# Hybrid retention and mLSTM layer with a Winograd-product feed-forward block

A Trainium2 kernel in Tile, and a series of changes to it. Each change is traced through the code, then its result is given.

The kernel runs four retention heads, then four mLSTM heads, over 1024 prompt tokens and 64 sample tokens, and follows them with the mLSTM gates, an output projection and a feed-forward block whose up and down products use Strassen–Winograd block sums. Dense products run on TensorE with each fp32 operand split into a high and a low part, while VectorE and ScalarE evacuate PSUM and GpSimd prepares weight sums. The buffer `tab` first holds the rotary tables `rot` and the constants reached through `rc`. Once the retention heads are done, the generator `weight_sums`, advanced one step per chunk group of the mLSTM heads, reuses `tab` as three slices in which it forms the sums S1 to S4 and stores them to the DRAM tile `sd`, where `weight_prep` reads them later. Semaphore waits come from tracked reads and writes of each tile in the order in which the code issues them.

## The inputs

The reference program's inputs, by name, type and shape:

~~~text
x_prompt: float32 [1, 1024, 1024]
x_sample: float32 [8, 8, 1024]
state_ret: float32 [1, 8, 4, 128, 128]
state_mlstm_C: float32 [1, 8, 4, 128, 128]
state_mlstm_n: float32 [1, 8, 4, 128]
state_mlstm_m: float32 [1, 8, 4]
cache_ffn_conv: float32 [1, 8, 2, 5632]
pre_mix_gain: float32 [1, 1024]
w_in: float32 [1, 1024, 4104]
b_gates: float32 [1, 8]
ret_head_gain: float32 [1, 512]
mlstm_head_gain: float32 [1, 512]
w_out: float32 [1, 1024, 1024]
post_mix_gain: float32 [1, 1024]
pre_ffn_gain: float32 [1, 1024]
w_up: float32 [1, 1024, 5632]
conv_w: float32 [1, 3, 5632]
conv_b: float32 [1, 5632]
w_down: float32 [1, 2816, 1024]
post_ffn_gain: float32 [1, 1024]
~~~

## The kernel

This version passes the check below. Parts that the changes do not touch are left out, as marked.

~~~python
import math
from contextlib import ExitStack, nullcontext
import numpy as np
import concourse.bass as bass
import concourse.tile as tile
from concourse import mybir
from concourse._compat import with_exitstack
F32 = mybir.dt.float32
F32R = mybir.dt.float32r
BF16 = mybir.dt.bfloat16
AF = mybir.ActivationFunctionType
ALU = mybir.AluOpType
P = 128
D = 1024
KT = D // P
LP = 1024
NB = 8
LS = 8
TS = NB * LS
T = LP + TS
CH = 128
NCH = LP // CH
Q = T // 4
BLK = tuple((Q * i, Q) for i in range(4))
PAST = 8192
NH = 4
DFF = 2816
JT = DFF // P
EPS = 1e-6
NEG = -1e30
SCALE = P ** -0.5
KH = JT // 2
HB = 2 * Q
PLAIN = 2
LG = [math.log1p(-(2.0 ** (-5 - h))) for h in range(NH)]
V_PREMIX, V_POSTMIX, V_PREFFN, V_POSTFFN, V_HEAD = 0, 8, 16, 24, 32
V_CW, V_CB, V_BG = 40, 40 + 132, 40 + 176
V_N = V_BG + 2
C_ID, C_BLK, C_RM, C_RMS = 0, 128, 136, 136 + 512
C_ZE, C_XI, C_XI2 = C_RMS + 256, C_RMS + 264, C_RMS + 300
C_N = C_XI2 + 36
X_NEG, X_NEGS, X_SEL = 0, 128, 192
X_N = 192 + 1024
def _tables():
# ... lines 45 to 72 left out
    pos = np.concatenate([np.arange(LP), np.tile(PAST + np.arange(LS), NB)]).astype(np.float32)
# ... lines 74 to 81 left out
def hybrid_layer_kernel(ctx: ExitStack, tc: tile.TileContext, a: dict, o: dict):
    nc = tc.nc
    PSUM = bass.MemoryType.PSUM
    pool = lambda name, **k: ctx.enter_context(tc.tile_pool(name=name, **k))
    def log_exp_tables(after=None):
        with tc.issue_after(after.ins) if after else nullcontext():
            nc.scalar.preload_act_table_set("natural_log_exp_and_others")
# ... lines 89 to 94 left out
    def slot(i, name, dt=F32R):
        return (bigp if i < 8 else fp).tile([P, 4, 2 * Q], dt, tag=f"x{i}", bufs=1, name=name)
    def quadrants(name, th):
        return [tuple(slot(4 * th + 2 * kh + i, f"{name}{'hl'[i]}_{th}{kh}") for i in range(2)) for kh in range(2)]
    def qcols(b):
        return slice(Q * (b % 2), Q * (b % 2) + Q)
    def flat(name, i, **k):
        t = bigp.tile([P, KT * Q], F32, tag=f"f{i}", name=f"{name}{i}")
        return t.rearrange("p (k n) -> p k n", **k) if k else t
    def bank(p, cols, name, rows=P, dt=F32):
        t = p.tile([P, 512], dt, tag="bank", name=name)
        return t[:rows, :cols]
    def stage_w(src, name):
        st = wp.tile([P, 2 * HB], F32, tag="wst", name=f"st_{name}")[:, :D]
        nc.sync.dma_start(st, src)
        return st
    def split_w(st, name, p=None, tag="w"):
        p = p or wp
        hi = p.tile([P, D], F32R, tag=tag + "hi", name=f"wh_{name}")
        lo = p.tile([P, D], F32R, tag=tag + "lo", name=f"wl_{name}")
        return split_to(st, hi, lo)
    def split_to(x, hi, lo, eng=nc.vector, after=None):
        act, dve = after or (None, None)
        with tc.issue_after(act.ins) if act else nullcontext():
            nc.scalar.activation(hi, x, AF.Copy)
        with tc.issue_after(dve.ins) if dve and eng is nc.vector else nullcontext():
            eng.tensor_tensor(lo, x, hi.bitcast(F32), ALU.subtract)
        return hi, lo
    def load_w(src, name, p=None, tag="w"):
        return split_w(stage_w(src, name), name, p, tag)
    def dense(ps, w, x, b):
        hi, lo = w
        for k in range(KT):
            ws = slice(k * P, (k + 1) * P)
            xh, xl = (t[:, k % 4, qcols(b)] for t in x[b // 2][k // 4])
            nc.tensor.matmul(ps, hi[:, ws], xh, start=k == 0, stop=False)
            nc.tensor.matmul(ps, hi[:, ws], xl, start=False, stop=False)
            nc.tensor.matmul(ps, lo[:, ws], xh, start=False, stop=k == KT - 1)
    def rstd_small(out, v, w, name, shape):
        l = w.tile(shape, F32, tag="rs_l", name=f"l_{name}")
        nc.scalar.activation(l, v, AF.Ln)
        r = w.tile(shape, F32, tag="rs_r", name=f"r_{name}")
        last["exp"] = nc.scalar.activation(r, l, AF.Exp, scale=-0.5)
        t = w.tile(shape, F32, tag="rs_t", name=f"t_{name}")
        nc.scalar.activation(t, r, AF.Square)
        nc.vector.scalar_tensor_tensor(t, t, -0.5, v, ALU.mult, ALU.mult)
        nc.vector.scalar_tensor_tensor(out, t, 1.5, r, ALU.add, ALU.mult)
    vec = cp.tile([P, V_N], F32, name="vec")
    ones = cp.tile([P, P], F32, name="ones")
    nc.gpsimd.memset(ones, 1.0)
    eps = cp.tile([P, 1], F32, name="eps")
    nc.gpsimd.memset(eps, EPS)
    def rstd_block(ssq, out, l, r, name, after=None):
        n = out.shape[1]
        ps = bank(psB, n, f"ssqb_{name}")
        with tc.issue_after(after.ins) if after else nullcontext():
            for i, x in enumerate(ssq if type(ssq) is list else [ssq]):
                nc.tensor.matmul(ps, ones, x, start=i == 0, stop=type(ssq) is not list or i == len(ssq) - 1)
        nc.vector.tensor_scalar(out, ps, 1.0 / D, EPS, ALU.mult, ALU.add)
        nc.scalar.activation(l, ps, AF.Ln, scale=1.0 / D, bias=eps)
# ... lines 155 to 158 left out
    def gain_split(x, gain, ops, b):
        for k in range(KT):
            g = vec[:, gain + k:gain + k + 1]
            hi, lo = (t[:, k % 4, qcols(b)] for t in ops[k // 4])
            nc.scalar.activation(hi, x[:, k, :], AF.Copy, scale=g)
            nc.vector.scalar_tensor_tensor(lo, x[:, k, :], g, hi.bitcast(F32), ALU.mult, ALU.subtract)
    def square_sum(x, acc, sq):
        for k in range(KT):
            o_ = sq[k % 2] if k else acc
            if k:
                nc.gpsimd.tensor_tensor(o_, x[:, k, :], x[:, k, :], ALU.mult)
            else:
                nc.scalar.activation(o_, x[:, k, :], AF.Square)
            if k:
                nc.vector.tensor_tensor(acc, acc, o_, ALU.add)
    def xcols(b):
        o0, n = BLK[b]
        return a["x"][:, KT * o0:KT * (o0 + n)].rearrange("p (k n) -> p k n", k=KT)
    mixctx = ExitStack()
    psA = mixctx.enter_context(tc.tile_pool(name="psA", bufs=2, space=PSUM))
    psB = mixctx.enter_context(tc.tile_pool(name="psB", bufs=6, space=PSUM))
    mpool = lambda name, **k: mixctx.enter_context(tc.tile_pool(name=name, **k))
    mp = mpool("mp", bufs=1)
    cst = mp.tile([P, C_RM], F32, name="cst")
    tab = mp.tile([P, 3 * D], F32, name="tab")
    rc = lambda c, n, rows=P: tab[:rows, 2 * T + c - C_RM:2 * T + c - C_RM + n]
    rb = mp.tile([P, T], F32, name="rb")
    ident = cst[:, C_ID:C_ID + P]
    tokp = mpool("tokp", bufs=5)
    m2 = mpool("m2", bufs=2)
    def tok(name, rows=P, dt=F32):
        return tokp.tile([P, T], dt, tag="tok", name=name)[:rows, :]
    h = []
    xs = [flat("x", b, k=KT) for b in range(4)]
    rot = [tab[:, i * T:(i + 1) * T] for i in range(2)]
    nc.sync.dma_start(vec, a["vec"])
    first = (2 * NH, 2 * NH + 1)
    staged = [stage_w(a["wi"][first[0]], f"in{first[0]}")]
    for b in range(4):
        xb = xs[b]
        for k in range(0, KT, 2):
            nc.sync.dma_start(xb[:, k:k + 2, :], xcols(b)[:, k:k + 2, :])
        if b == 0:
            staged.append(stage_w(a["wi"][first[1]], f"in{first[1]}"))
        if b == 1:
            for i in range(2):
                nc.sync.dma_start(rot[i], a["rot"][:, i * T:(i + 1) * T])
    nc.sync.dma_start(cst, a["cst"][:, :C_RM])
    nc.sync.dma_start(rc(C_RM, C_N - C_RM), a["cst"][:, C_RM:])
    nts = []
    wv = [split_w(st, f"in{i}") for st, i in zip(staged, first)]
    sums = [m2.tile([P, NB, 129], F32, tag=t, bufs=1, name=f"sums_{t}").rearrange("p s v -> p (s v)") for t in ("vx", "sb")]
    sqs = [m2.tile([P, Q], F32, tag="sw", name=f"sq{i}") for i in range(2)]
# ... lines 212 to 218 left out
    rcol = mp.tile([P, 9], F32, name="rcol")
    def pre_norm(b):
        o0, n = BLK[b]
        rstd_block(nts[b], rb[:, o0:o0 + n], *(sums[1][:, i * Q:(i + 1) * Q] for i in (1, 2)), f"pm{b}")
        for i in range(2):
            nc.vector.tensor_tensor(rot[i][:, o0:o0 + n], rot[i][:, o0:o0 + n], rb[:, o0:o0 + n], ALU.mult)
    def token_norms():
        ps = bank(psB, 9, "rcol")
        for c in range(9):
            m = CH if c < 8 else TS
            nc.tensor.matmul(ps[:m, c:c + 1], rb[:, c * CH:c * CH + m], ident[:, 0:1], start=True, stop=True)
        nc.vector.tensor_copy(rcol[:, :8], ps[:, :8])
        nc.vector.tensor_copy(rcol[:TS, 8:9], ps[:TS, 8:9])
    idb = mp.tile([P, P], BF16, name="idb")
    negb = mp.tile([P, P], BF16, name="negb")
    vts = [mp.tile([P, 2, 129], F32, name=f"vts{i}") for i in range(3)]
    negsb = mp.tile([P, TS], BF16, name="negsb")
    qx = mp.tile([P, NB * (TS + LS)], F32, name="qx")
    nc.gpsimd.memset(qx, 0.0)
    qown = qx.rearrange("p (s t) -> p s t", s=NB)[:, :, :LS]
    sel = mp.tile([100, 2, NH, P], F32R, name="sel")
    gates = []
    def gate_proj():
        xst = m2.tile([P, X_SEL], F32, tag="vx", bufs=1, name="xst")
        nc.sync.dma_start(xst, a["cx"][:, :X_SEL])
        xsel = m2.tile([P, X_N - X_SEL], F32, tag="sb", bufs=1, name="xsel")
        nc.sync.dma_start(xsel, a["cx"][:, X_SEL:])
        nc.vector.tensor_copy(idb, ident)
        nc.vector.tensor_copy(negb, xst[:, X_NEG:X_NEG + P])
        for t in vts:
            nc.gpsimd.memset(t[:, :, P:P + 1], 1.0)
        nc.vector.tensor_copy(negsb, xst[:, X_NEGS:X_NEGS + TS])
        nc.scalar.activation(sel, xsel[:100, :].rearrange("p (j h c) -> p j h c", j=2, h=NH), AF.Copy)
        fg = tok("fg", NH)
        ig = yT[3][:NH, 0, :]
        gates.extend([fg, ig])
        st = stage_w(a["wg"], "gates").rearrange("p (k c) -> p k c", k=KT)
        w = wp.tile([P, D], F32R, tag="whi", name="w_gates").rearrange("p (k c) -> p k c", k=KT)
        split_to(st[:, :, :64], w[:, :, :64], w[:, :, 64:])
        for b in range(4):
            o0, n = BLK[b]
            ps = bank(psA, n, f"gates{b}")
            for k in range(KT):
                for i, x in enumerate(h[b // 2][k // 4]):
                    nc.tensor.matmul(ps, w[:, k, :], x[:, k % 4, qcols(b)], start=k == i == 0,
                                     stop=k == KT - 1 and i == 1)
            gs = m2.tile([P, Q], F32, tag="sw", name=f"gs{b}")[:64, :n]
            nc.scalar.activation(gs, ps[64:, :], AF.Copy)
            nc.vector.tensor_tensor(gs, gs, ps[:64, :], ALU.add)
            nc.vector.tensor_tensor(fg[:, o0:o0 + n], gs[0:NH, :], rb[0:NH, o0:o0 + n], ALU.mult)
            nc.vector.tensor_tensor(ig[:, o0:o0 + n], gs[32:32 + NH, :], rb[32:32 + NH, o0:o0 + n], ALU.mult)
        nc.scalar.activation(fg, fg, AF.Identity, bias=vec[0:NH, V_BG:V_BG + 1])
        nc.scalar.activation(ig, ig, AF.Identity, bias=vec[0:NH, V_BG + 1:V_BG + 2])
    uihl = mp.tile([100, T], F32R, name="uihl")
    cols = mp.tile([P, 9, 3 * NH], F32, name="cols")
    small = mp.tile([NH, 4, 16], F32, name="small")
    mst, mend, uend = small[:, 0, :], small[:, 1, :], small[:, 2, :]
    def chunked(r):
        return (r[:, :LP].rearrange("p (c n) -> p c n", c=NCH), r[:, LP:].rearrange("p (c n) -> p c n", c=NB))
    def put_rows(j, r):
        p0 = 64 * j
        nc.scalar.activation(uihl[p0:p0 + NH, :], r, AF.Copy)
        nc.vector.tensor_tensor(uihl[p0 + 32:p0 + 32 + NH, :], r, uihl[p0:p0 + NH, :].bitcast(F32), ALU.subtract)
    def gate_rows():
        fg, ig = gates
        stk = yT[2][:68, 0, :]
        nc.gpsimd.memset(stk, 0.0)
        e = stk[0:NH, :]
        nc.scalar.activation(e, fg, AF.Abs)
        nc.scalar.activation(e, e, AF.Exp, scale=-1.0)
        w1 = yT[2][:NH, 1, :]
        nc.vector.tensor_scalar(w1, e, 1.0, None, ALU.add)
        yield
        nc.vector.scalar_tensor_tensor(e, w1, -1.0, e, ALU.add, ALU.subtract)
        yield
        nc.scalar.activation(w1, w1, AF.Ln)
        rw = yT[3][:NH, 1, :]
        nc.scalar.activation(rw, w1, AF.Exp, scale=-1.0)
        nc.vector.tensor_tensor(e, e, rw, ALU.mult)
        yield
        nc.vector.tensor_tensor(w1, w1, e, ALU.subtract)
        yield
        lf = fg
        nc.vector.scalar_tensor_tensor(lf, fg, 0.0, w1, ALU.min, ALU.subtract)
        yield
        rst = e
        nc.gpsimd.memset(rst, 1.0)
        rp, rs_ = chunked(rst)
        nc.gpsimd.memset(rp[:, :, 0:1], 0.0)
        nc.gpsimd.memset(rs_[:, :, 0:1], 0.0)
        bb = w1
        nc.vector.tensor_tensor_scan(bb, rst, lf, 0.0, ALU.mult, ALU.add)
        yield
        nc.vector.memset(mst[:, 0:1], NEG)
        yield
        nc.sync.dma_start(mst[:, 8:16], a["m0"])
        mm = rw
        nc.vector.tensor_tensor_scan(mm[:, :LP], lf[:, :LP], ig[:, :LP], NEG, ALU.add, ALU.max)
        yield
        for s in range(NB):
            sl = slice(LP + s * LS, LP + (s + 1) * LS)
            nc.vector.tensor_tensor_scan(mm[:, sl], lf[:, sl], ig[:, sl], mst[:, 8 + s:9 + s], ALU.add, ALU.max)
        nc.scalar.activation(stk[0:NH, :], mm, AF.Exp, scale=-1.0)
        for (src, i0) in zip(chunked(mm), (0, 8)):
            nc.vector.tensor_copy(mend[:, i0:i0 + 8], src[:, :, src.shape[2] - 1])
        nc.vector.tensor_copy(mst[:, 1:8], mend[:, 0:7])
        yield
        nc.sync.dma_start(o["m"], mend)
        u = mm
        nc.vector.tensor_tensor(u, bb, mm, ALU.subtract)
        yield
        aa = bb
        nc.vector.tensor_tensor(aa, ig, bb, ALU.subtract)
        yield
        nc.scalar.activation(stk[64:64 + NH, :], aa, AF.Copy)
        nc.gpsimd.memset(uihl.bitcast(F32), 0.0)
# ... lines 335 to 353 left out
    yT = []
    def proj(*jobs, mid=None, done=None, banks=lambda i, b: psA):
        ws = [j[2] if len(j) > 2 else load_w(a["wi"][j[0]], f"in{j[0]}") for j in jobs]
        for b in range(4):
            pss = []
            for i, (w, j) in enumerate(zip(ws, jobs)):
                pss.append(bank(banks(i, b), BLK[b][1], f"in{j[0]}_{b}"))
                dense(pss[-1], w, h, b)
            if mid:
                mid(b)
            for ps, j in zip(pss, jobs):
                j[1](b, ps)
            if done:
                done(b)
    def evac_copy(t):
        def f(b, ps):
            o0, n = BLK[b]
            nc.scalar.activation(t[:, o0:o0 + n], ps, AF.Copy)
        return f
    def evac_norm(t, scale):
        def f(b, ps):
            o0, n = BLK[b]
            nc.vector.scalar_tensor_tensor(t[:, o0:o0 + n], ps, scale, rb[:, o0:o0 + n], ALU.mult, ALU.mult)
        return f
    def evac_rot(t, name):
        def f(b, ps):
            o0, n = BLK[b]
            sw = m2.tile([P, Q], F32, tag="sw", name=f"sw_{name}{b}")[:, :n]
            nc.scalar.activation(sw[0:64, :], ps[64:128, :], AF.Copy)
            nc.scalar.activation(sw[64:128, :], ps[0:64, :], AF.Copy)
            nc.vector.tensor_tensor(t[:, o0:o0 + n], ps, rot[0][:, o0:o0 + n], ALU.mult)
            nc.vector.tensor_tensor(sw, sw, rot[1][:, o0:o0 + n], ALU.mult)
            nc.vector.tensor_tensor(t[:, o0:o0 + n], t[:, o0:o0 + n], sw, ALU.add)
        return f
    def csl(c):
        return slice(c * CH, c * CH + (CH if c < 8 else TS))
    def rows_of(c):
        return CH if c < 8 else TS
    def early_gate(hid):
        def f(b, ps):
            o0, n = BLK[b]
            z = m2.tile([P, Q], F32, tag="sw", name=f"z_{hid}{b}")[:, :n]
            y = yT[hid // 2][:, hid % 2, o0:o0 + n]
            nc.vector.tensor_tensor(z, ps, rb[:, o0:o0 + n], ALU.mult)
            last["sigmoid"] = nc.scalar.activation(y, z, AF.Sigmoid)
            nc.vector.tensor_tensor(y, y, z, ALU.mult)
        return f
    def late_gate(hid):
        z = tok(f"z_{hid}")
        def f(b, ps):
            o0, n = BLK[b]
            zb = z[:, o0:o0 + n]
            y = yT[hid // 2][:, hid % 2, o0:o0 + n]
            nc.vector.tensor_tensor(zb, ps, rb[:, o0:o0 + n], ALU.mult)
            with tc.issue_after(last["exp"].ins):
                last["sigmoid"] = nc.scalar.activation(zb, zb, AF.Sigmoid)
            nc.vector.tensor_tensor(y, y, zb, ALU.mult)
        return f
    EARLY = (0, 1, 2, 3)
    early = []
    def mix_head(hd, ml):
        nm = ("m" if ml else "r") + str(hd)
        hid = hd + (NH if ml else 0)
        W = 129 if ml else P
        if hid == 0:
            vs = [tok(f"v_r{i}") for i in range(2)]
            proj(*((i, evac_copy(t), w) for i, t, w in zip(first, vs, wv)))
            early.extend(vs)
        v = early.pop(0) if early else tok(f"v_{nm}")
        q, k = tok(f"q_{nm}"), tok(f"k_{nm}")
        if ml:
            proj((16 + hd, evac_norm(q, 1.0)))
            proj((20 + hd, evac_norm(k, SCALE)))
            proj((24 + hd, evac_copy(v)))
        else:
            eq, ek = evac_rot(q, f"q{nm}"), evac_rot(k, f"k{nm}")
            if hd == 0:
                proj((0, eq), mid=pre_norm, banks=lambda i, b: psB)
                proj((NH, ek))
            else:
                proj((hd, eq))
                proj((NH + hd, ek))
            if hd == 0:
                token_norms()
                yT.extend(flat("yT", i, k=2) for i in range(4))
            if hd > 1:
                proj((2 * NH + hd, evac_copy(v)))
            if hd == 0:
                for i in range(NH):
                    proj((12 + i, early_gate(i)))
                log_exp_tables(last["sigmoid"])
        sb = m2.tile([P, NB, 129], F32, tag="sb", bufs=1, name=f"sb_{nm}")
        nc.sync.dma_start(sb[:, :, :P], a["sc" if ml else "sr"][hd].rearrange("p (s v) -> p s v", s=NB))
        if ml:
            nc.sync.dma_start(sb[:, :, P], a["sn"][hd])
        dec = m2.tile([P, 16], F32, tag="dec", name=f"dec_{nm}")
        def front(cs):
            c0, L, n = cs[0], len(cs), rows_of(cs[0])
            nmc = f"{nm}{c0}"
            px = bank(psB, 512, f"x_{nmc}").rearrange("p (j i n) -> p j i n", j=2, i=2)
            for i, c in enumerate(cs):
                nc.tensor.transpose(px[:n, 0, i, :], k[:, csl(c)], ident)
                nc.tensor.transpose(px[:n, 1, i, :], v[:, csl(c)], ident)
            kz = m2.tile([P, 2, P], F32, tag="kz", name=f"kz_{nmc}")
            if ml:
                nc.vector.tensor_tensor(kz[:n, :L], px[:n, 0, :L, :],
                                        cols[:n, c0:c0 + L, NH + hd].unsqueeze(2).broadcast_to([n, L, P]), ALU.mult)
            else:
                zc = C_ZE + hd + (0 if c0 < 8 else NH)
                nc.vector.tensor_scalar(kz[:n, :L], px[:n, 0, :L, :], rc(zc, 1, n), None, ALU.mult)
            vt = vts[0]
            vts.append(vts.pop(0))
            for i, c in enumerate(cs):
                nc.scalar.activation(vt[:n, i, :P], px[:n, 1, i, :], AF.Copy, scale=rcol[:n, c:c + 1])
            qs = None
            if ml:
                pb = bank(psB, 512, f"w_{nmc}").rearrange("p (j i n) -> p j i n", j=2, i=2)
                cs_ = slice(c0 * CH, c0 * CH + L * n)
                flat2 = lambda j: pb[:, j].rearrange("p i n -> p (i n)")[:, :L * n]
                ins = nc.tensor.matmul(flat2(1), sel[:, 1, hd, :], uihl[:, cs_], start=True, stop=True)
                with tc.issue_after(ins.ins):
                    nc.tensor.matmul(flat2(0), sel[:, 0, hd, :], uihl[:, cs_], start=True, stop=False)
                wt = m2.tile([P, 2, P], F32, tag="wt", name=f"wt_{nmc}")
                for i, c in enumerate(cs):
                    nc.tensor.matmul(pb[:, 0, i, :n], idb, negb if c < 8 else negsb, start=False, stop=i == L - 1)
                for i, c in enumerate(cs):
                    nc.scalar.activation(wt[:n, i, :n], pb[:n, 0, i, :n], AF.Exp,
                                         bias=cols[:n, c, 2 * NH + hd:2 * NH + hd + 1])
                if c0 < 8:
                    nc.vector.tensor_copy(dec[:, c0:c0 + L], pb[:, 1, :, n - 1])
                else:
                    nc.vector.tensor_copy(dec[:, 8:16],
                                          flat2(1).rearrange("p (s l) -> p s l", s=NB)[:, :, LS - 1])
                qs = m2.tile([P, 2, P], F32, tag="qs", name=f"qs_{nmc}")
                qv = q[:, c0 * CH:c0 * CH + L * n].rearrange("p (i n) -> p i n", i=L)
                nc.vector.tensor_tensor(qs[:, :L, :n], qv, pb[:, 1, :L, :n], ALU.mult)
                mk = wt[:n, :L, :n]
            else:
                m = rc(C_RM + hd * P, P) if c0 < 8 else rc(C_RMS + hd * TS, TS, TS)
                mk = m.unsqueeze(1).broadcast_to([n, L, n])
            ps = bank(psB, 2 * P, f"s_{nmc}").rearrange("p (i n) -> p i n", i=2)[:n, :L, :n]
            for i, c in enumerate(cs):
                nc.tensor.matmul(ps[:, i, :], k[:, csl(c)], q[:, csl(c)], start=True, stop=True)
            pt = m2.tile([P, 2, P], F32, tag="pt", name=f"pt_{nmc}")
            nc.vector.tensor_tensor(pt[:n, :L, :n], ps, mk, ALU.mult)
            return kz, vt, qs, pt
        def stats(on, po, i0, L, n, mv, name):
            nc.scalar.activation(on[:n, i0:i0 + L, :W], po, AF.Copy)
            for i in range(i0, i0 + L):
                st = m2.tile([P, 6], F32, tag="bn", name=f"bn_{name}{i}")
                nc.vector.bn_stats(st[:n], on[:n, i, :P])
                nc.vector.bn_aggr(mv[:n, i, :], st[:n])
        def finish(on, mv, c0, L, name):
            n = rows_of(c0)
            sh = [n, L]
            small = lambda tag: m2.tile([P, 4], F32, tag=tag, name=f"{tag}_{name}")[:n, :L]
# ... lines 510 to 524 left out
            nc.vector.tensor_tensor(A, A, rd, ALU.mult)
            ps = bank(psB, L * n, f"yt_{name}")
            for i in range(L):
                nc.vector.tensor_scalar(on[:n, i, :P], on[:n, i, :P], mv[:n, i, 0:1], A[:, i:i + 1],
                                        ALU.subtract, ALU.mult)
                nc.tensor.transpose(ps[:, i * n:(i + 1) * n], on[:n, i, :P], ident[:n, :n])
            y = yT[hid // 2][:, hid % 2, c0 * CH:c0 * CH + L * n]
            gain = vec[:, V_HEAD + hid:V_HEAD + hid + 1]
            if hid in EARLY:
                nc.vector.scalar_tensor_tensor(y, ps, gain, y, ALU.mult, ALU.mult)
            else:
                nc.scalar.activation(y, ps, AF.Copy, scale=gain)
        def sample(kz, vt, qs, pt):
            qv = qs[:, 0, :TS] if ml else q[:, LP:]
            nc.vector.tensor_copy(qown, qv.rearrange("p (s l) -> p s l", s=NB))
            po = bank(psB, W, f"o_{nm}8", rows=TS)
            nc.tensor.matmul(po, pt[:TS, 0, :TS], vt[:TS, 0, :W], start=True, stop=False)
            for i in range(NB):
                nc.tensor.matmul(po, qx[:, i * TS:(i + 1) * TS], sb[:, i, :W], start=False, stop=i == NB - 1)
            on = m2.tile([P, 4, 129], F32, tag="on", bufs=3, name=f"on_{nm}s")
            mv = m2.tile([P, 4, 2], F32, tag="mv", bufs=3, name=f"mv_{nm}s")
            stats(on, po.unsqueeze(1), 0, 1, TS, mv, f"{nm}s")
            vx = m2.tile([TS, NB, 129], F32, tag="vx", bufs=1, name=f"vx_{nm}")[:, :, :W]
            e = nc.vector if hid > 2 else nc.gpsimd
            e.tensor_tensor(vx, vt[:TS, 0, :W].unsqueeze(1).broadcast_to([TS, NB, W]),
                            cst[:TS, C_BLK:C_BLK + NB].unsqueeze(2).broadcast_to([TS, NB, W]), ALU.mult)
            if ml:
                e.tensor_tensor(sb, sb, dec[:, 8:16].unsqueeze(2).broadcast_to([P, NB, W]), ALU.mult)
            step = 3 if ml else 4
            for j in range(0, NB, step):
                m = min(step, NB - j)
                up = bank(psB, m * W, f"us_{nm}{j}").rearrange("p (s v) -> p s v", s=m)
                nc.tensor.matmul(up, kz[:TS, 0, :], vx[:, j:j + m, :], start=True, stop=True)
                sj = sb[:, j:j + m, :W]
                if ml:
                    nc.vector.tensor_tensor(sj, sj, up, ALU.add)
                else:
                    nc.vector.scalar_tensor_tensor(sj, sj, math.exp(LS * LG[hd]), up, ALU.mult, ALU.add)
            nc.sync.dma_start(o["cs" if ml else "ss"][hd].rearrange("p (s v) -> p s v", s=NB), sb[:, :, :P])
            if ml:
                nc.sync.dma_start(o["ns"][hd], sb[:, :, P])
            return lambda: finish(on, mv, 8, 1, f"{nm}s")
        S = None
        g = math.exp(CH * LG[hd])
        group = {}
        def pair_of(c0, kz, vt, qs, pt):
            nonlocal S
            if c0 % 4 == 0:
                group["on"] = m2.tile([P, 4, 129], F32, tag="on", bufs=3, name=f"on_{nm}{c0}")
                group["mv"] = m2.tile([P, 4, 2], F32, tag="mv", bufs=3, name=f"mv_{nm}{c0}")
# ... lines 575 to 580 left out
            for i in range(2):
                c = c0 + i
                with tc.issue_after(prev.ins) if prev else nullcontext():
                    prev = nc.tensor.matmul(po[:, i, :], pt[:, i, :], vt[:, i, :W], start=True, stop=c == 0)
                    if c:
                        prev = nc.tensor.matmul(po[:, i, :], qs[:, i, :] if ml else q[:, csl(c)], S,
                                                start=False, stop=True)
                S2 = m2.tile([P, 129], F32, tag="S", bufs=3, name=f"S_{nm}{c}")[:, :W]
                if c == 0:
                    nc.vector.tensor_copy(S2, pu[:, i, :])
                else:
                    nc.vector.scalar_tensor_tensor(S2, S, dec[:, c:c + 1] if ml else g, pu[:, i, :],
                                                   ALU.mult, ALU.add)
                S = S2
# ... lines 595 to 599 left out
        ready = front(order[0])
        for i, cs in enumerate(order):
            cur, ready = ready, front(order[i + 1]) if i + 1 < len(order) else None
            done = sample(*cur) if cs == [8] else pair_of(cs[0], *cur)
            if todo:
                todo()
            todo = done
            next(rows, None)
        nc.sync.dma_start(o["cp" if ml else "sp"][hd], S)
        todo()
    sd = dr.tile([JT, P, 4, D // 2], F32, name="sd")
    def weight_sums():
        parts = [(j, c) for j in range(PLAIN, JT) for c in range(2)]
        cols = lambda c: slice(c * 256, c * 256 + 256)
        held = []
        def queued(f, *args):
            with tc.issue_after(last["sums"].ins) if "sums" in last else nullcontext():
                last["sums"] = f(*args)
        def fetch(i):
            if i < len(parts):
                j, c = parts[i]
                g = tab[:, i % 3 * D:(i % 3 + 1) * D].rearrange("p (b n) -> p b n", b=4)
                for q in range(2):
                    queued(nc.gpsimd.dma_start, g[:, q::2, :], a["wu"][j, q].rearrange("p (b n) -> p b n", b=2)[:, :, cols(c)])
                held.append(g)
        fetch(0)
        fetch(1)
        for i, (j, c) in enumerate(parts):
            g = held.pop(0)
            a11, a22, a12, a21 = (g[:, i, :] for i in range(4))
            for o_, x, y, op in ((a21, a11, a21, ALU.subtract), (a22, a22, a21, ALU.subtract),
                                 (a11, a22, a11, ALU.add), (a12, a12, a22, ALU.subtract)):
                queued(nc.gpsimd.tensor_tensor, o_, x, y, op)
            queued(nc.gpsimd.dma_start, sd[j][:, :, cols(c)], g)
            fetch(i + 2)
            if c:
                yield
    rows = iter(())
    for hd in range(NH):
        mix_head(hd, False)
        if hd == 0:
            gate_proj()
            rows = gate_rows()
    for _ in rows:
        pass
    rows = weight_sums()
    for hd in range(NH):
        mix_head(hd, True)
    for _ in rows:
        pass
    mx = []
    def mix_split(b):
        if b % 2 == 0:
            mx.append(quadrants("m", b // 2))
        o0, n = BLK[b]
        for k in range(0, KT, 2):
            hi, lo = (t[:, k % 4:k % 4 + 2, qcols(b)] for t in mx[b // 2][k // 4])
            x = yT[k // 2][:, :, o0:o0 + n]
            nc.scalar.activation(hi, x, AF.Copy)
            nc.vector.tensor_tensor(lo, x, hi.bitcast(F32), ALU.subtract)
    proj((28, late_gate(4)))
    proj((29, late_gate(5)))
    proj((30, late_gate(6)), (31, late_gate(7)), done=mix_split)
    log_exp_tables(last["sigmoid"])
    mixctx.close()
    psA = psB = pool("psF", bufs=8, space=PSUM)
    x1d = dr.tile([P, KT * T], F32, name="x1d")
    bd = dr.tile([KH, P, 7 * HB], F32, name="bd")
    BD = {n: i * HB for i, n in enumerate(("B11", "B21", "B22", "T1", "T3", "T4", "T2"))}
    def x1cols(b):
        o0, n = BLK[b]
        return x1d[:, KT * o0:KT * (o0 + n)].rearrange("p (k n) -> p k n", k=KT)
    UW = 2 + LP + 10 * NB
    CW = UW - 2
    fp = pool("fp", bufs=2)
    ttile = lambda name: fp.tile([P, 3 * Q], F32, tag="t", name=name)
    utile = lambda name, i, dt=F32: fp.tile([P, UW], dt, tag="Ux"[i % 2], name=name)
    wtag = [0]
    def wtile():
        wtag[0] += 1
        return (wp, "w") if wtag[0] % 4 in (1, 2) else (fp, "d")
    mo = [[flat("mo", 2 * kh + th, k=4) for th in range(2)] for kh in range(2)]
    quarter = lambda kh, b: mo[kh][b // 2][:, :, qcols(b)]
    wo = []
    def load_wo():
        m = len(wo)
        if m in (4, 6):
            wx.extend(slot(m + 4 + i, f"wo{'hl'[i]}{m}").rearrange("p k n -> p (k n)") for i in range(2))
# ... lines 688 to 715 left out
        def first():
            for kh in range(2):
                x = slot(6 + kh, f"xr{kh}_{b}", F32).rearrange("p k n -> p (k n)") if b == 3 else utile(f"xr{kh}_{b}", 1)
                x = x[:, :4 * Q].rearrange("p (k n) -> p k n", k=4)
                nc.sync.dma_start(x, xcols(b)[:, 4 * kh:4 * kh + 4, :])
                xr.append(x)
            st["r"] = t[1]
            rstd_block(t[0], t[1], t[2], t[0], f"po{b}", last.get("fill"))
        def residual(kh):
            m = quarter(kh, b)
            nc.vector.tensor_tensor(m, m, st["r"].unsqueeze(1).broadcast_to([P, 4, Q]), ALU.mult)
            (nc.gpsimd if kh and b == 3 else nc.vector).tensor_tensor(m, m, xr[kh], ALU.add)
            nc.scalar.activation(xr[kh], m, AF.Square)
            nc.sync.dma_start(x1cols(b)[:, 4 * kh:4 * kh + 4, :], m)
            nc.vector.tensor_tensor(xr[kh][:, :2], xr[kh][:, :2], xr[kh][:, 2:], ALU.add)
# ... lines 731 to 739 left out
    X = {}
    def split(name, i, x, eng=nc.vector):
        split_to(x, *(t[:, :, qcols(i)] for t in X[name]), eng, (last["sq"], last["acc"]))
    def operands(name, s0):
        X[name] = [slot(s0 + i, f"{name}{'hl'[i]}") for i in range(2)]
    def combine(i, eng):
        q = {(kh, th): mo[kh][th][:, :, qcols(i)] for kh in range(2) for th in range(2)}
        eng.tensor_tensor(q[0, 0], q[0, 1], q[0, 0], ALU.subtract)
        nc.gpsimd.tensor_tensor(q[0, 1], q[1, 1], q[0, 1], ALU.subtract)
        eng.tensor_tensor(q[1, 1], q[1, 1], q[0, 0], ALU.subtract)
        nc.gpsimd.tensor_tensor(q[1, 0], q[1, 0], q[1, 1], ALU.subtract)
    def first_half(i):
        for kh, name in enumerate(("B1", "B2")):
            if i == 0:
                operands(name, 2 * kh)
            split(name, i, mo[kh][0][:, :, qcols(i)])
    def second_half(i):
        for kh, name in enumerate(("B4", "B3")):
            if i == 0:
                operands(name, 10 - 2 * kh)
            split(name, i, mo[kh][1][:, :, qcols(i)])
# ... lines 761 to 766 left out
    cache = fp.tile([P, 2 * JT, 9, 2], F32, bufs=1, name="cache")
    nc.sync.dma_start(cache, a["cache"].rearrange("p (j s t) -> p j s t", j=2 * JT, s=9))
    seq = lambda v: v.rearrange("p (s t) -> p s t", s=NB)
    def weight_prep(j):
        plain = j < PLAIN
        ws = {}
        def parts(i, x, *names):
            p, tag = wtile()
            n = len(names) * D // 2
            hi = p.tile([P, D], F32R, tag=tag + "hi", name=f"wh_up{j}_{i}")[:, :n]
            lo = p.tile([P, D], F32R, tag=tag + "lo", name=f"wl_up{j}_{i}")[:, :n]
            split_to(x, hi, lo, nc.vector, (last["sq"], last["acc"]) if i in (1, 2) else None)
            for c, name in enumerate(names):
                cols = slice(c * D // 2, (c + 1) * D // 2)
                ws[name] = hi[:, cols], lo[:, cols]
        parts(0, stage_w(a["wu"][j, 0], f"up{j}_0"), "A11", "A12")
        if plain:
            parts(3, stage_w(a["wu"][j, 1], f"up{j}_1"), "A22", "A21")
            yield ws
            return
        yield ws
        sums = sd[j].rearrange("p b n -> p (b n)")
        for i, names in ((1, ("S1", "S2")), (2, ("S4", "S3"))):
            parts(i, stage_w(sums[:, (i - 1) * D:i * D], f"up{j}_{i}"), *names)
            yield
        st = fp.tile([P, D // 2], F32, tag="s1", bufs=1, name=f"st_up{j}_3")
        nc.sync.dma_start(st, a["wu"][j, 1][:, :D // 2])
        parts(3, st, "A22")
        yield
    def half(U, th, i):
        b = 2 * th + i
        o0 = BLK[b][0]
        if b < 3:
            return [(U[:, 2 + o0:2 + o0 + Q], lambda v: v)]
        n1 = LP - o0
        return [(U[:, 2 + o0:2 + LP], lambda v: v[:, :n1]),
                (seq(U[:, 2 + LP:UW])[:, :, 2:], lambda v: seq(v[:, n1:]))]
    def up_products(j, ws):
        rows = []
        def begin():
            for c, jt in (("g", j), ("v", JT + j)):
                U = utile(f"U{c}{j}", j)
                nc.gpsimd.memset(U[:, 0:2], 0.0)
                nc.gpsimd.tensor_copy(seq(U[:, 2 + LP:UW])[:, :, 0:2], cache[:, jt, 1:, :])
                rows.append(U)
            return rows
        first = lambda i: half(rows[1], 0, i)[0][0]
        def add(U, th, i, ps, x=None):
            for o_, c in half(U, th, i):
                nc.vector.tensor_tensor(o_, o_ if x is None else c(x), c(ps), ALU.add)
        def add_s4(i, ps):
            for (o_, c), (x, _) in zip(half(rows[0], 1, i), half(rows[1], 1, i)):
                nc.vector.tensor_tensor(o_, x, c(ps), ALU.add)
        def add_s3(i, ps):
            add(rows[1], 1, i, ps)
            add(rows[1], 0, i, ps)
# ... lines 823 to 867 left out
    norm, add0, add1, scale = post_mix(3, acc)
    def plain(j, ws, rows, b):
        ops = [X[n] for n in (("B1", "B2") if b < 2 else ("B4", "B3"))]
        for U, wn in zip(rows, (("A11", "A12"), ("A21", "A22"))):
# ... lines 872 to 882 left out
    def begin_plain(j):
        ws = next(weight_prep(j))
        firsts.append((j, ws, up_products(j, ws)[1]()))
# ... lines 886 to 913 left out
    X["T4"] = [bigp.tile([P, 4, 2 * Q], F32R, tag=f"f{i}", name=f"T4{'hl'[i]}") for i in range(2)]
# ... lines 915 to 933 left out
    SEQ = (("A11", "B11"), ("A12", "B21"), ("S3", "T3"), ("S2", "T2"), ("S1", "T1"), ("S4", "B22"), ("A22", "T4"))
    PLACE = {"A11": 0, "A21": 512, "A12": 1024, "A22": 1536, "S1": 0, "S3": 512, "S4": 1024, "S2": 512}
    LAST = len(SEQ) - 1
    SLOTS = (0, 1, 2, 3, 4, 5, 10, 11, 8, 9, 6)
    raw = [slot(i, f"wd{p}", F32).rearrange("p k n -> p (k n)") for p, i in enumerate(SLOTS)]
    ring_a = [p.tile([P, D], F32R, tag=tag, name=f"ra_{tag}{i}")
              for p, tags in ((wp, ("whi", "wlo")), (fp, ("dhi", "dlo"))) for i in range(2) for tag in tags]
    ring_b = [wp.tile([P, 2 * HB], F32R, tag="wst", name=f"rb{i}") for i in range(2)]
# ... lines 942 to 947 left out
    def halves(x, hi, lo):
        nc.scalar.activation(hi, x, AF.Copy)
        nc.vector.tensor_tensor(lo, x, hi.bitcast(F32), ALU.subtract)
        return hi, lo
# ... lines 952 to 954 left out
    def load_quad(name, p):
        c = PLACE[name] % D
        with tc.issue_after(last["rb"].ins):
            nc.sync.dma_start(quad(p, name), a["wd"][2 * p + PLACE[name] // D, :, c:c + 512])
# ... lines 959 to 995 left out
    def ready(consumed):
        while state["next"] < min(consumed + 8, steps):
            prep(state["next"])
            state["next"] += 1
        while state["late"] < min(consumed + 8 - LAST * KH, KH):
            prep_a(LAST, state["late"])
            state["late"] += 1
# ... lines 1003 to 1063 left out
    def load_x1(b):
        x1[b] = slot(SLOTS[2 + b], f"x1r_{b}", F32).rearrange("p k n -> p (k n)").rearrange("p (k n) -> p k n", k=KT)
        nc.sync.dma_start(x1[b], x1cols(b))
        if b % 2 == 0:
            t = slot(SLOTS[6 + b // 2], f"fin{b}", F32).rearrange("p k n -> p (k n)")
            for i in range(2):
                fin[b + i] = t[:, 2 * i * Q:(2 * i + 1) * Q], t[:, (2 * i + 1) * Q:2 * (i + 1) * Q]
    def norm_rows(b):
        rstd_block(acc[b], *fin[b], acc[b][0] if b == 1 else acc[b], f"fin{b}", last["dn"] if b != 1 else None)
# ... lines 1073 to 1099 left out
_OUTS = {
# ... lines 1101 to 1103 left out
def _layout(i):
    f = lambda v: np.asarray(v, dtype=np.float32)
    c = np.ascontiguousarray
    x = np.concatenate([f(i["x_prompt"])[0], f(i["x_sample"]).reshape(TS, D)], 0).T.reshape(KT, P, T)
    x = x.transpose(1, 0, 2)
    d = {"x": np.concatenate([x[:, :, o0:o0 + n].reshape(P, KT * n) for o0, n in BLK], 1)}
    tiles = lambda w: w.reshape(KT, P, -1, P).transpose(2, 1, 0, 3).reshape(-1, P, KT * P)
    wi = f(i["w_in"])[0]
    d["wi"] = tiles(wi[:, :4096])
    wg = np.zeros((D, P), np.float32)
    wg[:, 0:NH] = wi[:, 4096 + NH:]
    wg[:, 32:32 + NH] = wi[:, 4096:4096 + NH]
    d["wg"] = tiles(wg)[0]
    d["wo"] = tiles(f(i["w_out"])[0])
    wu = f(i["w_up"])[0].reshape(2, 4, P, 2, JT, P).transpose(4, 0, 3, 2, 1, 5).reshape(JT, 4, P, 4 * P)
    d["wu"] = np.stack([np.concatenate([wu[:, q], wu[:, r]], 2) for q, r in ((0, 2), (3, 1))], 1)
    d["wd"] = f(i["w_down"])[0].reshape(JT, P, D)
    col = lambda v: f(v).reshape(-1, P).T
    bg = np.zeros((P, 2), np.float32)
    bg[0:NH, 0] = f(i["b_gates"])[0, NH:]
    bg[0:NH, 1] = f(i["b_gates"])[0, :NH]
    d["vec"] = np.concatenate([
        col(i["pre_mix_gain"]), col(i["post_mix_gain"]), col(i["pre_ffn_gain"]), col(i["post_ffn_gain"]),
        col(i["ret_head_gain"]), col(i["mlstm_head_gain"]), col(i["conv_w"]), col(i["conv_b"]), bg], 1)
    d["cst"], d["cx"], d["rot"] = _tables()
    d["sr"] = f(i["state_ret"])[0].transpose(1, 2, 0, 3).reshape(NH, P, NB * P)
    d["sc"] = f(i["state_mlstm_C"])[0].transpose(1, 3, 0, 2).reshape(NH, P, NB * P)
# ... lines 1131 to 1135 left out
def _results(r):
    c = np.ascontiguousarray
    y = np.concatenate([r["y"][:, KT * o0:KT * (o0 + n)].reshape(P, KT, n) for o0, n in BLK], 2)
    y = y.transpose(2, 1, 0).reshape(T, D)
    cp = r["cp"]
# ... lines 1141 to 1151 left out
def kernel(**inputs):
# ... lines 1153 to 1156 left out
    for name, v in _layout(inputs).items():
        arrays[f"in_{name}"] = v
        a[name] = nc.dram_tensor(f"in_{name}", v.shape, F32, kind="ExternalInput").ap()
    for name, shape in _OUTS.items():
        o[name] = nc.dram_tensor(f"out_{name}", shape, F32, kind="ExternalOutput").ap()
# ... lines 1162 to 1166 left out
~~~

## The check

Each version is built for the chip and then run in the instruction-level simulator with its race detector on. The run must end, and the outputs must be finite and agree with the reference within bounds. A version can fail by a data race (a PSUM bank conflict among them), a semaphore race, a deadlock, NaN or inf, wrong values, a read of memory that it has not written, or a refusal by the build. The simulator fills memory that was never written with NaN and refuses most reads of bytes that still belong to an earlier tile. Tile gives a tile its slot at its first write; tiles of one tag take their slots in the order in which the code first writes them, while other ready work may be reordered; a deadlock over slots is found when the kernel is built.

## Change 1, to the kernel above

~~~diff
--- before.py
+++ after.py
@@ -619,18 +619,17 @@
             if i < len(parts):
                 j, c = parts[i]
                 g = tab[:, i % 3 * D:(i % 3 + 1) * D].rearrange("p (b n) -> p b n", b=4)
-                for q in range(2):
-                    queued(nc.gpsimd.dma_start, g[:, q::2, :], a["wu"][j, q].rearrange("p (b n) -> p b n", b=2)[:, :, cols(c)])
+                nc.gpsimd.dma_start(g, a["wu"][j].rearrange("p (b n) -> p b n", b=4)[:, :, cols(c)])
                 held.append(g)
         fetch(0)
         fetch(1)
         for i, (j, c) in enumerate(parts):
             g = held.pop(0)
-            a11, a22, a12, a21 = (g[:, i, :] for i in range(4))
+            a12, a11, a22, a21 = (g[:, i, :] for i in range(4))
             for o_, x, y, op in ((a21, a11, a21, ALU.subtract), (a22, a22, a21, ALU.subtract),
                                  (a11, a22, a11, ALU.add), (a12, a12, a22, ALU.subtract)):
-                queued(nc.gpsimd.tensor_tensor, o_, x, y, op)
-            queued(nc.gpsimd.dma_start, sd[j][:, :, cols(c)], g)
+                nc.gpsimd.tensor_tensor(o_, x, y, op)
+            nc.gpsimd.dma_start(sd[j][:, :, cols(c)], g)
             fetch(i + 2)
             if c:
                 yield
@@ -779,18 +778,23 @@
             for c, name in enumerate(names):
                 cols = slice(c * D // 2, (c + 1) * D // 2)
                 ws[name] = hi[:, cols], lo[:, cols]
-        parts(0, stage_w(a["wu"][j, 0], f"up{j}_0"), "A11", "A12")
+        def staged(src, i):
+            st = wp.tile([P, 2 * HB], F32, tag="wst", name=f"st_up{j}_{i}")[:, :D]
+            nc.sync.dma_start(st.rearrange("p (b n) -> p b n", b=2), src)
+            return st
+        wu = a["wu"][j].rearrange("p (b n) -> p b n", b=4)
+        parts(0, staged(wu[:, :2], 0), "A12", "A11")
         if plain:
-            parts(3, stage_w(a["wu"][j, 1], f"up{j}_1"), "A22", "A21")
+            parts(3, staged(wu[:, 2:], 1), "A22", "A21")
             yield ws
             return
         yield ws
-        sums = sd[j].rearrange("p b n -> p (b n)")
-        for i, names in ((1, ("S1", "S2")), (2, ("S4", "S3"))):
-            parts(i, stage_w(sums[:, (i - 1) * D:i * D], f"up{j}_{i}"), *names)
-            yield
+        parts(1, staged(sd[j][:, 1:3], 1), "S1", "S2")
+        yield
+        parts(2, staged(sd[j][:, 0::3], 2), "S4", "S3")
+        yield
         st = fp.tile([P, D // 2], F32, tag="s1", bufs=1, name=f"st_up{j}_3")
-        nc.sync.dma_start(st, a["wu"][j, 1][:, :D // 2])
+        nc.sync.dma_start(st, wu[:, 2])
         parts(3, st, "A22")
         yield
     def half(U, th, i):
@@ -1116,7 +1120,7 @@
     d["wg"] = tiles(wg)[0]
     d["wo"] = tiles(f(i["w_out"])[0])
     wu = f(i["w_up"])[0].reshape(2, 4, P, 2, JT, P).transpose(4, 0, 3, 2, 1, 5).reshape(JT, 4, P, 4 * P)
-    d["wu"] = np.stack([np.concatenate([wu[:, q], wu[:, r]], 2) for q, r in ((0, 2), (3, 1))], 1)
+    d["wu"] = np.concatenate([wu[:, q] for q in (2, 0, 3, 1)], 2)
     d["wd"] = f(i["w_down"])[0].reshape(JT, P, D)
     col = lambda v: f(v).reshape(-1, P).T
     bg = np.zeros((P, 2), np.float32)
~~~

The change stores the four blocks of `wu` in one row per `j`, fetches them in `weight_sums` with one DMA, drops `queued` there, and adapts `weight_prep` to the new order. Two things are to be checked: whether `_layout`, `g`, `sd` and the names given to `parts` agree on every block, and whether accesses to the three slices of `tab` stay correctly ordered without `queued`.

`_layout` now concatenates blocks `(2, 0, 3, 1)`. The old stacking used 0 and 2 as `"A11", "A12"` and 3 and 1 as `"A22", "A21"`, so the row is A12, A11, A22, A21. `fetch` copies 256 columns of each block into `g` in that order, and the unpack reads `a12, a11, a22, a21`. The in-place operations leave S4, S1, S2, S3 in `g` and in `sd[j]`. `sd[j][:, 1:3]` goes to `"S1", "S2"`, `sd[j][:, 0::3]` to `"S4", "S3"`, `wu[:, :2]` to `"A12", "A11"`, and `wu[:, 2]` to `"A22"`. Every name meets its block.

`queued` added issue order only; waits come from tracked accesses to `tab`. The Trainium skill's page "DMA: Bandwidth & Descriptors" says dependent DMAs are ordered by a completion semaphore, not by their queue. `fetch(i + 2)` writes the slice of part i - 1, whose store was traced one trip earlier, so it waits for that store. The generator is created after every retention head has returned from its last `todo()`, so reads of `rot` and `rc` precede the first fetch. The slices stay ordered.

Verdict: it passes the check.

Result: the version passed the check.

## Change 2, to the kernel above

~~~diff
--- before.py
+++ after.py
@@ -626,11 +626,11 @@
         fetch(1)
         for i, (j, c) in enumerate(parts):
             g = held.pop(0)
-            a11, a22, a12, a21 = (g[:, i, :] for i in range(4))
+            a12, a11, a22, a21 = (g[:, i, :] for i in range(4))
             for o_, x, y, op in ((a21, a11, a21, ALU.subtract), (a22, a22, a21, ALU.subtract),
                                  (a11, a22, a11, ALU.add), (a12, a12, a22, ALU.subtract)):
-                queued(nc.gpsimd.tensor_tensor, o_, x, y, op)
-            queued(nc.gpsimd.dma_start, sd[j][:, :, cols(c)], g)
+                nc.gpsimd.tensor_tensor(o_, x, y, op)
+            nc.gpsimd.dma_start(sd[j][:, :, cols(c)], g)
             fetch(i + 2)
             if c:
                 yield
~~~

The change unpacks `g` in `weight_sums` in a different block order and issues the four subtractions and additions and the store to `sd` without `queued`. Two things are to be checked: whether the names `a12`, `a11`, `a22`, `a21` match the blocks that `fetch` loads and `weight_prep` later reads, and whether each slice of `tab` is stored before the next `fetch` overwrites it.

`_layout` still stacks `((0, 2), (3, 1))`, so `a["wu"][j, 0]` holds A11 and A12, and `a["wu"][j, 1]` holds A22 and A21. `fetch` writes them through `g[:, q::2, :]`: q = 0 fills blocks 0 and 2, q = 1 blocks 1 and 3. `g` is A11, A22, A12, A21. The new unpack calls block 0 `a12`, block 1 `a11` and block 2 `a22`, so only `a21` is right.

The four operations then leave A11 - A12 + A22 - A21 in block 0, A12 + A21 in block 1, A12 - A22 + A21 in block 2 and A22 - A21 in block 3. `weight_prep` reads blocks 0 and 1 as `"S1", "S2"` and 2 and 3 as `"S4", "S3"`. S1 should be A21 + A22 and S3 A11 - A21; all four are wrong for every j from `PLAIN` on.

On `tab`, `fetch(i + 2)` reuses the slice of part i - 1, whose store was traced earlier and is waited for as a tracked read, so the slices are safe. The mixer states never use `wu` and stay right; the layer output and the convolution caches, built from the up products, come out wrong.

Verdict: it gives wrong values.

Result: the version gave wrong values.

~~~text
output 0 (1, 1024, 1024): relative error 7.014e-01 (under 2e-2 is asked for); farthest at (0, 934, 63): 1.146906852722168 for -6.017795562744141
output 1 (8, 8, 1024): relative error 8.253e-01 (under 2e-2 is asked for); farthest at (7, 5, 565): 0.5764255523681641 for -5.526800155639648
output 2 (1, 1, 4, 128, 128): relative error 4.916e-07 (under 2e-2 is asked for); farthest at (0, 0, 3, 53, 56): -0.7536965608596802 for -0.7536987662315369
output 3 (1, 8, 4, 128, 128): relative error 4.576e-07 (under 2e-2 is asked for); farthest at (0, 6, 2, 78, 60): -1.2742434740066528 for -1.2742444276809692
output 4 (1, 1, 4, 128, 128): relative error 2.538e-06 (under 2e-2 is asked for); farthest at (0, 0, 0, 14, 29): 0.3725320100784302 for 0.3725353479385376
[cut]
~~~

## Change 3, to the kernel above

~~~diff
--- before.py
+++ after.py
@@ -175,12 +175,13 @@
         o0, n = BLK[b]
         return a["x"][:, KT * o0:KT * (o0 + n)].rearrange("p (k n) -> p k n", k=KT)
     mixctx = ExitStack()
+    psB = mixctx.enter_context(tc.tile_pool(name="psB", bufs=6, space=PSUM))
     psA = mixctx.enter_context(tc.tile_pool(name="psA", bufs=2, space=PSUM))
-    psB = mixctx.enter_context(tc.tile_pool(name="psB", bufs=6, space=PSUM))
     mpool = lambda name, **k: mixctx.enter_context(tc.tile_pool(name=name, **k))
     mp = mpool("mp", bufs=1)
     cst = mp.tile([P, C_RM], F32, name="cst")
     tab = mp.tile([P, 3 * D], F32, name="tab")
+    wq = mp.tile([P, 2, 2, 2 * P], F32, name="wq")
     rc = lambda c, n, rows=P: tab[:rows, 2 * T + c - C_RM:2 * T + c - C_RM + n]
     rb = mp.tile([P, T], F32, name="rb")
     ident = cst[:, C_ID:C_ID + P]
@@ -410,6 +411,7 @@
             nc.vector.tensor_tensor(y, y, zb, ALU.mult)
         return f
     EARLY = (0, 1, 2, 3)
+    turns = {"wq": 0}
     early = []
     def mix_head(hd, ml):
         nm = ("m" if ml else "r") + str(hd)
@@ -441,6 +443,7 @@
             if hd == 0:
                 for i in range(NH):
                     proj((12 + i, early_gate(i)))
+                    next(wsums)
                 log_exp_tables(last["sigmoid"])
         sb = m2.tile([P, NB, 129], F32, tag="sb", bufs=1, name=f"sb_{nm}")
         nc.sync.dma_start(sb[:, :, :P], a["sc" if ml else "sr"][hd].rearrange("p (s v) -> p s v", s=NB))
@@ -473,7 +476,8 @@
                 ins = nc.tensor.matmul(flat2(1), sel[:, 1, hd, :], uihl[:, cs_], start=True, stop=True)
                 with tc.issue_after(ins.ins):
                     nc.tensor.matmul(flat2(0), sel[:, 0, hd, :], uihl[:, cs_], start=True, stop=False)
-                wt = m2.tile([P, 2, P], F32, tag="wt", name=f"wt_{nmc}")
+                wt, qs = (wq[:, turns["wq"] % 2, i].rearrange("p (i n) -> p i n", i=2) for i in range(2))
+                turns["wq"] += 1
                 for i, c in enumerate(cs):
                     nc.tensor.matmul(pb[:, 0, i, :n], idb, negb if c < 8 else negsb, start=False, stop=i == L - 1)
                 for i, c in enumerate(cs):
@@ -484,7 +488,6 @@
                 else:
                     nc.vector.tensor_copy(dec[:, 8:16],
                                           flat2(1).rearrange("p (s l) -> p s l", s=NB)[:, :, LS - 1])
-                qs = m2.tile([P, 2, P], F32, tag="qs", name=f"qs_{nmc}")
                 qv = q[:, c0 * CH:c0 * CH + L * n].rearrange("p (i n) -> p i n", i=L)
                 nc.vector.tensor_tensor(qs[:, :L, :n], qv, pb[:, 1, :L, :n], ALU.mult)
                 mk = wt[:n, :L, :n]
@@ -605,35 +608,43 @@
                 todo()
             todo = done
             next(rows, None)
+            if hid > 2 or i % 2:
+                next(wsums, None)
         nc.sync.dma_start(o["cp" if ml else "sp"][hd], S)
         todo()
     sd = dr.tile([JT, P, 4, D // 2], F32, name="sd")
     def weight_sums():
         parts = [(j, c) for j in range(PLAIN, JT) for c in range(2)]
         cols = lambda c: slice(c * 256, c * 256 + 256)
-        held = []
+        own = wq.rearrange("p a b n -> p (a b) n")
+        free = [tab[:, i * D:(i + 1) * D].rearrange("p (b n) -> p b n", b=4) for i in range(3)]
         def queued(f, *args):
             with tc.issue_after(last["sums"].ins) if "sums" in last else nullcontext():
                 last["sums"] = f(*args)
-        def fetch(i):
-            if i < len(parts):
+        def fetch(i, g):
+            j, c = parts[i]
+            for q in range(2):
+                queued(nc.gpsimd.dma_start, g[:, q::2, :], a["wu"][j, q].rearrange("p (b n) -> p b n", b=2)[:, :, cols(c)])
+        def stretch(i0, i1, tiles, ahead):
+            for i in range(i0, min(i0 + ahead, i1)):
+                fetch(i, tiles[(i - i0) % len(tiles)])
+            for i in range(i0, i1):
                 j, c = parts[i]
-                g = tab[:, i % 3 * D:(i % 3 + 1) * D].rearrange("p (b n) -> p b n", b=4)
-                for q in range(2):
-                    queued(nc.gpsimd.dma_start, g[:, q::2, :], a["wu"][j, q].rearrange("p (b n) -> p b n", b=2)[:, :, cols(c)])
-                held.append(g)
-        fetch(0)
-        fetch(1)
-        for i, (j, c) in enumerate(parts):
-            g = held.pop(0)
-            a11, a22, a12, a21 = (g[:, i, :] for i in range(4))
-            for o_, x, y, op in ((a21, a11, a21, ALU.subtract), (a22, a22, a21, ALU.subtract),
-                                 (a11, a22, a11, ALU.add), (a12, a12, a22, ALU.subtract)):
-                queued(nc.gpsimd.tensor_tensor, o_, x, y, op)
-            queued(nc.gpsimd.dma_start, sd[j][:, :, cols(c)], g)
-            fetch(i + 2)
-            if c:
+                g = tiles[(i - i0) % len(tiles)]
+                if ahead == 0:
+                    fetch(i, g)
+                a11, a22, a12, a21 = (g[:, n, :] for n in range(4))
+                for o_, x, y, op in ((a21, a11, a21, ALU.subtract), (a22, a22, a21, ALU.subtract),
+                                     (a11, a22, a11, ALU.add), (a12, a12, a22, ALU.subtract)):
+                    queued(nc.gpsimd.tensor_tensor, o_, x, y, op)
+                queued(nc.gpsimd.dma_start, sd[j][:, :, cols(c)], g)
+                if 0 < ahead and i + ahead < i1:
+                    fetch(i + ahead, tiles[(i + ahead - i0) % len(tiles)])
                 yield
+        yield from stretch(0, 10, [own], 0)
+        yield from stretch(10, 15, [free[0], free[1], own], 2)
+        yield from stretch(15, len(parts), free, 2)
+    wsums = weight_sums()
     rows = iter(())
     for hd in range(NH):
         mix_head(hd, False)
@@ -642,10 +653,9 @@
             rows = gate_rows()
     for _ in rows:
         pass
-    rows = weight_sums()
     for hd in range(NH):
         mix_head(hd, True)
-    for _ in rows:
+    for _ in wsums:
         pass
     mx = []
     def mix_split(b):
@@ -659,7 +669,8 @@
             nc.vector.tensor_tensor(lo, x, hi.bitcast(F32), ALU.subtract)
     proj((28, late_gate(4)))
     proj((29, late_gate(5)))
-    proj((30, late_gate(6)), (31, late_gate(7)), done=mix_split)
+    proj((30, late_gate(6)))
+    proj((31, late_gate(7)), done=mix_split)
     log_exp_tables(last["sigmoid"])
     mixctx.close()
     psA = psB = pool("psF", bufs=8, space=PSUM)
~~~

The change puts `wt` and `qs` in a shared buffer `wq`, advances `weight_sums` from the first retention head on in three stretches over `wq` and `tab`, and splits the last `proj`. Two things are to be checked: whether every part held in `own` is stored before an mLSTM `front` writes `wq`, and whether each slice in `free` is written only after the last reads of `rot` and `rc` there.

A head makes five trips, four chunk pairs and `[8]`. `next(wsums)` runs four times after the early gates, twice in each of heads 0 to 2 and five times in head 3: 4 + 6 + 5 = 15 steps before the mLSTM heads. Steps 1 to 10 fetch, sum and store parts 0 to 9 in `own`, each within one step. In `stretch(10, 15, ...)` parts 10 to 14 use `free[0]`, `free[1]`, `own`, `free[0]`, `free[1]`. Part 12 is fetched into `own` at step 11 and stored at step 13, trip i = 2 of head 3. The first mLSTM `front` is traced later, so its writes to `wq` wait for that store and destroy nothing.

`free[0]` and `free[1]` cover columns 0 to 2047 of `tab` and are first written at step 11, trip 0 of head 3. `evac_rot`, the last reader of `rot`, ran in that head's projections before the loop. The end of `rot`, from column 2048, and `rc`, columns 2176 to 3023, lie in `free[2]`. Its first write is `fetch(17, ...)` at step 16, in the first mLSTM head, after head 3's final `todo()`. Tracked accesses keep both orders.

Verdict: it passes the check.

Result: the version passed the check.

## Change 4, on top of change 3

~~~diff
--- before.py
+++ after.py
@@ -443,7 +443,6 @@
             if hd == 0:
                 for i in range(NH):
                     proj((12 + i, early_gate(i)))
-                    next(wsums)
                 log_exp_tables(last["sigmoid"])
         sb = m2.tile([P, NB, 129], F32, tag="sb", bufs=1, name=f"sb_{nm}")
         nc.sync.dma_start(sb[:, :, :P], a["sc" if ml else "sr"][hd].rearrange("p (s v) -> p s v", s=NB))
~~~

The change removes the `next(wsums)` that followed each early gate projection, so every later step of `weight_sums` handles an earlier part than before. Two things are to be checked: whether `free[0]` and `free[1]` are first written after the last read of `rot`, and whether a part fetched into `own` is summed and stored before `front` of an mLSTM head writes `wt` and `qs` into `wq`.

Without the four early calls, heads 0 to 2 give two steps each and head 3 five: 11 steps before the mLSTM heads instead of 15. `free[0]` and `free[1]` are first written at step 11, trip i = 4 of head 3, long after `evac_rot` read `rot` in that head's projections. This place holds.

Step 11 opens `stretch(10, 15, ...)`, sums part 10 and ends with `fetch(12, ...)` into `tiles[2]`, which is `own`. Part 12 is due at step 13, trip 1 of the first mLSTM head. Before it, `front(order[0])`, `front(order[1])` and `front(order[2])` write `wq` at turns 0, 1, 0. Tracking makes them wait for the DMA, and then they overwrite the weights, because `own` is `wq` itself. Step 13 subtracts and adds `wt` and `qs` values and stores them to `sd` for j = 2 + 6 = 8, so those up products and caches are wrong.

The same step writes `a22` over block 1, the `qs` of `order[2]` that trip 2 still reads, so that head's output is wrong too. The states are formed from `kz`, `vt`, `dec` and the earlier state, not from `wt` or `qs`, and stay right.

Verdict: it gives wrong values.

Result: the version gave wrong values.

~~~text
output 0 (1, 1024, 1024): relative error 6.705e-01 (under 2e-2 is asked for); farthest at (0, 1005, 872): -4.158281326293945 for 1.9926910400390625
output 1 (8, 8, 1024): relative error 7.052e-01 (under 2e-2 is asked for); farthest at (5, 1, 681): -3.476547956466675 for 2.518152952194214
output 2 (1, 1, 4, 128, 128): relative error 4.916e-07 (under 2e-2 is asked for); farthest at (0, 0, 3, 53, 56): -0.7536965608596802 for -0.7536987662315369
output 3 (1, 8, 4, 128, 128): relative error 4.576e-07 (under 2e-2 is asked for); farthest at (0, 6, 2, 78, 60): -1.2742434740066528 for -1.2742444276809692
output 4 (1, 1, 4, 128, 128): relative error 2.538e-06 (under 2e-2 is asked for); farthest at (0, 0, 0, 14, 29): 0.3725320100784302 for 0.3725353479385376
[cut]
~~~

## Change 5, on top of change 3

~~~diff
--- before.py
+++ after.py
@@ -166,7 +166,7 @@
         for k in range(KT):
             o_ = sq[k % 2] if k else acc
             if k:
-                nc.gpsimd.tensor_tensor(o_, x[:, k, :], x[:, k, :], ALU.mult)
+                last["sums"] = nc.gpsimd.tensor_tensor(o_, x[:, k, :], x[:, k, :], ALU.mult)
             else:
                 nc.scalar.activation(o_, x[:, k, :], AF.Square)
             if k:
@@ -303,10 +303,10 @@
         nc.vector.scalar_tensor_tensor(lf, fg, 0.0, w1, ALU.min, ALU.subtract)
         yield
         rst = e
-        nc.gpsimd.memset(rst, 1.0)
+        nc.vector.memset(rst, 1.0)
         rp, rs_ = chunked(rst)
-        nc.gpsimd.memset(rp[:, :, 0:1], 0.0)
-        nc.gpsimd.memset(rs_[:, :, 0:1], 0.0)
+        nc.vector.memset(rp[:, :, 0:1], 0.0)
+        nc.vector.memset(rs_[:, :, 0:1], 0.0)
         bb = w1
         nc.vector.tensor_tensor_scan(bb, rst, lf, 0.0, ALU.mult, ALU.add)
         yield
@@ -548,11 +548,10 @@
             mv = m2.tile([P, 4, 2], F32, tag="mv", bufs=3, name=f"mv_{nm}s")
             stats(on, po.unsqueeze(1), 0, 1, TS, mv, f"{nm}s")
             vx = m2.tile([TS, NB, 129], F32, tag="vx", bufs=1, name=f"vx_{nm}")[:, :, :W]
-            e = nc.vector if hid > 2 else nc.gpsimd
-            e.tensor_tensor(vx, vt[:TS, 0, :W].unsqueeze(1).broadcast_to([TS, NB, W]),
-                            cst[:TS, C_BLK:C_BLK + NB].unsqueeze(2).broadcast_to([TS, NB, W]), ALU.mult)
+            nc.vector.tensor_tensor(vx, vt[:TS, 0, :W].unsqueeze(1).broadcast_to([TS, NB, W]),
+                                    cst[:TS, C_BLK:C_BLK + NB].unsqueeze(2).broadcast_to([TS, NB, W]), ALU.mult)
             if ml:
-                e.tensor_tensor(sb, sb, dec[:, 8:16].unsqueeze(2).broadcast_to([P, NB, W]), ALU.mult)
+                nc.vector.tensor_tensor(sb, sb, dec[:, 8:16].unsqueeze(2).broadcast_to([P, NB, W]), ALU.mult)
             step = 3 if ml else 4
             for j in range(0, NB, step):
                 m = min(step, NB - j)
@@ -608,7 +607,7 @@
                 todo()
             todo = done
             next(rows, None)
-            if hid > 2 or i % 2:
+            if hid > 2 or i % 2 == 0:
                 next(wsums, None)
         nc.sync.dma_start(o["cp" if ml else "sp"][hd], S)
         todo()
@@ -619,7 +618,7 @@
         own = wq.rearrange("p a b n -> p (a b) n")
         free = [tab[:, i * D:(i + 1) * D].rearrange("p (b n) -> p b n", b=4) for i in range(3)]
         def queued(f, *args):
-            with tc.issue_after(last["sums"].ins) if "sums" in last else nullcontext():
+            with tc.issue_after(last["sums"].ins):
                 last["sums"] = f(*args)
         def fetch(i, g):
             j, c = parts[i]
@@ -641,9 +640,9 @@
                 if 0 < ahead and i + ahead < i1:
                     fetch(i + ahead, tiles[(i + ahead - i0) % len(tiles)])
                 yield
-        yield from stretch(0, 10, [own], 0)
-        yield from stretch(10, 15, [free[0], free[1], own], 2)
-        yield from stretch(15, len(parts), free, 2)
+        yield from stretch(0, 13, [own], 0)
+        yield from stretch(13, 18, [free[0], free[1], own], 2)
+        yield from stretch(18, len(parts), free, 2)
     wsums = weight_sums()
     rows = iter(())
     for hd in range(NH):
@@ -653,9 +652,10 @@
             rows = gate_rows()
     for _ in rows:
         pass
+    rows = weight_sums()
     for hd in range(NH):
         mix_head(hd, True)
-    for _ in wsums:
+    for _ in rows:
         pass
     mx = []
     def mix_split(b):
@@ -669,8 +669,7 @@
             nc.vector.tensor_tensor(lo, x, hi.bitcast(F32), ALU.subtract)
     proj((28, late_gate(4)))
     proj((29, late_gate(5)))
-    proj((30, late_gate(6)))
-    proj((31, late_gate(7)), done=mix_split)
+    proj((30, late_gate(6)), (31, late_gate(7)), done=mix_split)
     log_exp_tables(last["sigmoid"])
     mixctx.close()
     psA = psB = pool("psF", bufs=8, space=PSUM)
~~~

The change moves several GpSimd operations to VectorE, alters the steps and stretches of `wsums`, runs a second `weight_sums()` as `rows` during the mLSTM heads, and rejoins the last two projections. Two things are to be checked: whether live `wt` and `qs` in `wq` survive each step of `rows`, and whether `last["sums"]` is set before `queued` first reads it.

`own` is all of `wq`, and `rows = weight_sums()` starts a second generator at `stretch(0, 13, [own], 0)`. In trip 0 of the first mLSTM head, `front(order[1])` has written `qs` at turn 1, `wq[:, 1, 1]`. Then `next(rows, None)` runs `fetch(0, own)` over all four blocks and sums them in place. Trip 1 afterwards takes `order[1]`'s `qs` from there, in `pair_of`, and multiplies with A11 - A21. `wt` is already spent, since `front` forms `pt` itself. The mLSTM outputs are wrong; the states use `kz`, `vt` and `dec` and stay right.

`square_sum` assigns `last["sums"]` for k = 1 to 7, and `pre_norm` consumes the sums in `nts` during head 0's query projection, ahead of the first `next(wsums)`. The entry exists.

A second fault comes later: `wsums` keeps stepping through `free`. At the fourteenth mLSTM trip `rows` fetches part 14 into `free[1]`, where `wsums` holds part 31. `wsums` sums it in place, `rows` sums it again, and `sd` for j = 9 is wrong.

Verdict: it gives wrong values.

Result: the version gave wrong values.

~~~text
output 0 (1, 1024, 1024): relative error 7.886e-01 (under 2e-2 is asked for); farthest at (0, 278, 854): 5.111359119415283 for -2.2312240600585938
output 1 (8, 8, 1024): relative error 8.160e-01 (under 2e-2 is asked for); farthest at (2, 7, 263): -2.2699360847473145 for 3.8588736057281494
output 2 (1, 1, 4, 128, 128): relative error 4.916e-07 (under 2e-2 is asked for); farthest at (0, 0, 3, 53, 56): -0.7536965608596802 for -0.7536987662315369
output 3 (1, 8, 4, 128, 128): relative error 4.576e-07 (under 2e-2 is asked for); farthest at (0, 6, 2, 78, 60): -1.2742434740066528 for -1.2742444276809692
output 4 (1, 1, 4, 128, 128): relative error 2.538e-06 (under 2e-2 is asked for); farthest at (0, 0, 0, 14, 29): 0.3725320100784302 for 0.3725353479385376
[cut]
~~~
